# A change to a kernel

A Trainium2 kernel in raw Bass. Each change is traced through the code before it is run; then its result is given, and at the end why.

## The inputs

From the reference program:

~~~python
D_MODEL = 1024
BATCH = 1
SEQ = 256
DEPTH = 1
DEC_BATCH = 8
DEC_SEQ = 4
PAST_LEN = 2048
PAGE_SIZE = 128
ML_H = 4
ML_DK = 128
ML_DV = 128
ML_W = ML_H * ML_DV
MLSTM_CHUNK = 64
GD_H = 4
GD_DK = 128
GD_DV = 128
GD_W = GD_H * GD_DV
GD_CONV_CH = 2 * GD_H * GD_DK + GD_W
CONV_W = 4
GDN_CHUNK = 64
XA_H = 4
XA_DH = 128
XA_W = XA_H * XA_DH
MEM_LEN = 256
N_GROUPS = 4
EXPERTS_PER_GROUP = 4
N_EXPERTS = N_GROUPS * EXPERTS_PER_GROUP
TOP_K_IN_GROUP = 2
D_EXPERT = 512
EPS = 1e-6
IN_SIZES = (ML_H * ML_DK, ML_H * ML_DK, ML_W, ML_H, ML_H, ML_W,
            GD_CONV_CH, GD_H, GD_H, GD_W,
            XA_W,
            D_MODEL, D_MODEL, D_MODEL)
N_IN = sum(IN_SIZES)
kernel_name = 'hybrid_mlstm_gdn_memxattn_hmoe_step'
~~~

The reference program's inputs, by name, type and shape:

~~~text
x_prompt: float32 [1, 256, 1024]
x_sample: float32 [8, 4, 1024]
mem_prompt: float32 [1, 256, 1024]
cache_mem_k: float32 [1, 8, 256, 4, 128]
cache_mem_v: float32 [1, 8, 256, 4, 128]
state_mlstm_C: float32 [1, 8, 4, 128, 128]
state_mlstm_n: float32 [1, 8, 4, 128]
state_mlstm_m: float32 [1, 8, 4]
state_gdn_S: float32 [1, 8, 4, 128, 128]
state_gdn_conv: float32 [1, 8, 3, 1536]
norm_mix: float32 [1, 1024]
w_in: float32 [1, 1024, 7696]
b_igate: float32 [1, 4]
b_fgate: float32 [1, 4]
mlstm_norm: float32 [1, 512]
conv_w: float32 [1, 4, 1536]
a_log: float32 [1, 4]
dt_bias: float32 [1, 4]
gdn_norm: float32 [1, 128]
mem_norm: float32 [1, 1024]
w_mem_kv: float32 [1, 1024, 1024]
w_br_mlstm: float32 [1, 512, 1024]
w_br_gdn: float32 [1, 512, 1024]
w_br_xattn: float32 [1, 512, 1024]
w_out: float32 [1, 1024, 1024]
norm_ffn: float32 [1, 1024]
w_router_group: float32 [1, 1024, 4]
b_router_group: float32 [1, 4]
w_router_expert: float32 [1, 1024, 16]
b_router_expert: float32 [1, 16]
w_exp_gate: float32 [1, 16, 1024, 512]
w_exp_up: float32 [1, 16, 1024, 512]
w_exp_down: float32 [1, 16, 512, 1024]
final_norm: float32 [1024]
~~~

## The kernel

This version passes the check below. Parts that the changes do not touch are left out, as marked.

~~~python
from contextlib import ExitStack
import numpy as np
import concourse.bass as bass
from concourse import mybir
F32 = mybir.dt.float32
I32 = mybir.dt.int32
ALU = mybir.AluOpType
ACT = mybir.ActivationFunctionType
AX = mybir.AxisListType
D = 1024
KD = D // 128
SEQ, NB, DS = 256, 8, 4
NS = NB * DS
T = SEQ + NS
TILES = [(0, 128), (128, 128), (SEQ, NS)]
# ... lines 16 to 25 left out
G, EG = 4, 4
E = G * EG
SLOTS = 64
EPS = 1e-6
NEG = -1e30
RING, UNIT = 6, 4096
# ... lines 32 to 34 left out
ARENA, SMALL = 19056, 1620
# ... lines 36 to 46 left out
C_ID, C_NEGP, C_NEGS, C_LVL = 0, 128, 256, 288
# ... lines 48 to 52 left out
C_FIRST = C_TRI + 128
C_N = C_FIRST + 3 * EG
C_RST = C_N
C_Z = C_RST + T
C_ALL = C_Z + D
NONE = 4096.0
PASS_STEPS, POOL_TICKS = 15, 16
def constants():
# ... lines 61 to 77 left out
    t[:, C_FIRST:C_FIRST + 3 * EG] = np.arange(3 * EG) % EG != 0
# ... lines 79 to 81 left out
def build(nc, a, out):
# ... lines 83 to 108 left out
    def place(start, *shape):
        n = int(np.prod(shape[1:]))
        assert start + n <= ARENA, (start, shape)
        v = arena[0:shape[0], start:start + n]
        if len(shape) == 3:
            v = v.rearrange("p (a b) -> p a b", b=shape[2])
        if len(shape) == 4:
            v = v.rearrange("p (a b c) -> p a b c", b=shape[2], c=shape[3])
        return v, start + n
# ... lines 118 to 141 left out
    ring_full = [sem(f"ring_full{s}") for s in range(RING + 2)]
# ... lines 143 to 161 left out
    def sg(name):
        if name not in S:
            S[name] = sem(name)
        return S[name]
# ... lines 166 to 182 left out
    xin, p = place(5828, 128, 5, D)
    memT, p = place(p, 128, KD, MEM)
    junk, p = place(p, 128, D)
# ... lines 186 to 268 left out
    kds = cst[:, C_SEL:C_SEL + DH]
    vn_stack = cst[:, C_LVL:C_LVL + DH]
    vns = cst[0:NS, C_LVL + 256:C_LVL + 256 + W]
    Ss[0], q = spare(S0_, 128, NB, DH)
    Ss[1], q = spare(q, 128, NB, DH)
    Ss[2], q = spare(0, 128, NB, DH)
    Ss[3], q = spare(q, 128, NB, DH)
    x2, p = place(ARENA - 3 * D, 128, 3, D)
    sid = ctx.enter_context(nc.sbuf_tensor("sid", [128, 6], mybir.dt.uint32))
    xrows = nc.dram_tensor("moe_in", (E * SLOTS, D), F32, kind="Internal").ap()
    zrows = nc.dram_tensor("moe_out", ((E - EG) * SLOTS, D), F32, kind="Internal").ap()
    hT_flat = hT[:, :, :].rearrange("p a b -> p (a b)")
    PAIR_STEP = B1
    h2p, p = place(B0, 128, 3, D)
    assert p <= PAIR_STEP
    x2T = hT[:, :, :]
    hg, p = place(M0, 128, KD, 4 * SLOTS)
    assert PAIR_STEP + UNIT <= M0 and p <= ARENA - 3 * D
# ... lines 287 to 292 stand in the diff
              place(PAIR_STEP + UNIT, NS, EG * SLOTS)[0]]
    assert B0 + 3 * D + EG * SLOTS <= PAIR_STEP and PAIR_STEP + UNIT + EG * SLOTS <= M0
    yrows = ring[:, 2:4, :].rearrange("p a b -> p (a b)")[:, 0:3 * D].rearrange("p (t n) -> p t n", t=3)
    scaled = [xg[0][:, 0:512], xg[0][:, 512:1024], xg[1][:, 0:512]]
    gfin = cst[:, C_LVL + 512:C_LVL + 512 + D]
    assert C_LVL + 512 + D <= C_BCOL
    outp = [hT_flat[:, D:2 * D], brT[2][:, :, :].rearrange("p a b -> p (a b)")[:, 0:D]]
    actb = brT[0][:, :, :].rearrange("p a b -> p (a b)")[:, 512:1024].rearrange("p (a b) -> p a b", a=2)
    actT = [brT[0][:, :, :].rearrange("p a b -> p (a b)")[:, 256 * j:256 * j + 256] for j in range(2)]
    actT += [cst[:, C_LVL + 256 * j:C_LVL + 256 * j + 256] for j in range(2)]
    OUT_ORDER = ((0, 0), (0, 1), (2, 0), (2, 1), (1, 0), (1, 1))
    LAST_ORDER = (2, 0, 1)
    route = brT[1][:, :, :].rearrange("p a b -> p (a b)")
    sel = route[:, 0:6 * E].rearrange("p (t k e) -> p t k e", t=3, k=2)
    prod = route[:, 6 * E:12 * E].rearrange("p (t k e) -> p t k e", t=3, k=2)
    slot0, rank2, past, sidf, w_in_pass, w_low = (route[:, 12 * E + 8 * j:12 * E + 8 * j + 6] for j in range(6))
    ea = route[:, 256:768].rearrange("p (a b) -> p a b", a=2)
    FIRST_PAIRS = 2
    pick = [route[:, 768:768 + 6 * SLOTS].rearrange("p (t n) -> p t n", t=3),
            place(UNIT + D, 128, 3, 2 * SLOTS)[0]][0:FIRST_PAIRS]
# ... lines 313 to 322 left out
    not_in = tiny(128, 3, EG)[:, :, 0:2 * FIRST_PAIRS]
    first_rank = tiny(128, 3, EG)[:, :, 0:2 * FIRST_PAIRS]
# ... lines 325 to 354 left out
    for kind, j, n in (("br", 0, 0), ("gate", 0, 0), ("gate", 0, 1), ("gate", 2, 0), ("br", 2, 0), ("gate", 2, 1),
# ... lines 356 to 359 left out
        else:
            units.append((("gate", j, n), cols_of(w_in, O_GATE + j * D + n * 512)))
# ... lines 362 to 369 left out
    def unit_ready(name):
        n = unit_no[name]
        return ring_full[UNIT_SLOT[n]], 16 * UNIT_SLOT[0:n + 1].count(UNIT_SLOT[n])
# ... lines 373 to 375 left out
    GROUP += [("aT", e, 2) for e in range(4)] + [("dn", j, 3 + j % 2) for j in range(4)]
# ... lines 377 to 391 left out
    PAIR_SLOTS = [6, 2, 4, 0]
    NPAIR = len(PAIR_SLOTS)
    slot_before = [max((n for n in range(NU) if UNIT_SLOT[n] == s_), default=-1) for s_ in range(8)]
    def pair_no(kind, e, g):
        return 6 * g + G_PAIRS[g].index(("gu", e) if kind in "gu" else ("d", e // 2))
    def gslot(kind, e, g):
        return PAIR_SLOTS[pair_no(kind, e, g) % NPAIR] + ((kind == "u") if kind in "gu" else e % 2)
    def gunits(s_):
        if s_ < RING:
            return ring[:, s_:s_ + 2, :]
# ... lines 402 to 404 left out
    def gunit(kind, e, g):
        s_ = gslot(kind, e, g)
        return ring[:, s_, :] if s_ < RING else arena[:, (s_ - RING) * PAIR_STEP:(s_ - RING) * PAIR_STEP + UNIT]
    def pair_rows(rows, pr_, g):
        r = SLOTS * (EG * g + 2 * pr_)
# ... lines 410 to 412 left out
    def gready(kind, e, p, g):
        s_ = gslot(kind, e, g)
        before = UNIT_SLOT.count(s_)
        return ring_full[s_], p * (16 * 6 * G // NPAIR) + 16 * (before + pair_no(kind, e, g) // NPAIR + 1)
# ... lines 417 to 428 left out
    def lmoved(kind, j, p):
        b, n = l_order(kind, j, p)
        return free[b], n + 1
    def tokens_use(pr_, nn, t):
        return ("ys", pr_) if t == 2 else (("y", pr_, nn), t)
# ... lines 434 to 439 left out
    def gfilled(kind, j, p, g):
        b, n = g_order(kind, j, p, g)
        return full[b], n + 1
    def gtaken(kind, j, p, g):
        b, n = g_order(kind, j, p, g)
        return free[b], n
    def moved(kind, j, p, g):
        b, n = g_order(kind, j, p, g)
        return free[b], n + 1
    def gbank(kind, j):
        return PS[:, g_uses[(kind, j)][0], :]
    def gfull(kind, j):
        return full[g_uses[(kind, j)][0]]
    def gfree(kind, j):
        return free[g_uses[(kind, j)][0]]
    FILL = [[[0], [1], [2], [3], [4]], [[5], [6], [7], [], [8]]]
    GATES = [(j, c) for j in (0, 2) for c in range(KD)] + [(1, c) for c in range(6)]
    BRANCHES = [(j, c) for j in (0, 2) for c in range(KD)]
    PART_AT = [{"caches": "GGG", "raw": "G", "turned": "GG", "forms": "B", "KK": "GGGG", "X0": "B", "X1": "G", "Y1": "G", "X2": "G", "Y2": "G", "X3": "B",
                "Y3": "G", "X4": "G", "Y4": "G", "X5": "G", "Y5": "B", "wT": "GG", "vn0": "GGB", "vn1": "GGGGB",
                "hb": "GGGGGGGG"},
               {"raw": "B", "forms": "GG", "KK": "GG", "X0": "B", "X1": "G", "Y1": "G", "X2": "G", "Y2": "G", "X3": "B",
                "Y3": "G", "X4": "G", "Y4": "G", "X5": "G", "Y5": "B", "wT": "GG", "vn0": "BGG", "vn1": "BGGGGB",
# ... lines 463 to 469 stand in the diff
        g, b = done["G"], done["B"]
        while g < 4 * len(GATES) or b < len(BRANCHES):
            for part in "GGGGB":
                if part == "G" and g < 4 * len(GATES):
                    order.append(part)
                    g += 1
                if part == "B" and b < min(len(BRANCHES), g // 4):
                    order.append(part)
                    b += 1
        return order
    block = ctx.enter_context(nc.Block())
    @block.tensor
    def _(pe):
        def use(name, b):
            uses[name] = (b, count[b])
            if count[b]:
                pe.wait_ge(free[b], count[b])
# ... lines 487 to 833 left out
        def branch(j, c, b=7):
# ... lines 835 to 837 left out
            for k in range(H):
                ins = pe.matmul(o[:, 0:T], unit(("br", j))[:, D * k + 128 * c:D * k + 128 * c + 128], brT[j][:, k, :],
# ... lines 840 to 1010 left out
        for which in rest_of(parts_done):
# ... lines 1012 to 1032 left out
        def turn_x2(t, hf):
# ... lines 1034 to 1036 left out
            for c in range(4):
                ins = pe.transpose(o[:, c * n:(c + 1) * n], x2[0:n, t, 512 * hf + 128 * c:512 * hf + 128 * c + 128],
# ... lines 1039 to 1102 left out
        def turn_slots(pr_, p, g):
            picked = g == 0 and isinstance(p, int)
            if not picked:
                pe.wait_ge(*((sg(f"xg{pr_}"), 16 * (3 * p + g)) if g else (sg(f"xf{pr_}"), 16 * p)))
            for hf in range(2):
                if picked:
                    pe.wait_ge(*taken(("pick", pr_, hf)))
                pe.wait_ge(*gtaken("xT", 2 * pr_ + hf, p, g))
                o = gbank("xT", 2 * pr_ + hf)
                for c in range(4):
                    ins = pe.transpose(o[:, 128 * c:128 * c + 128],
                                       xg[pr_][:, 512 * hf + 128 * c:512 * hf + 128 * c + 128], ident)
                ins.then_inc(gfull("xT", 2 * pr_ + hf), 1)
        def last_group(p):
            g = G - 1
            gate_up(0, p, g)
            turn_weights(p)
            gate_up(1, p, g)
            turn_act(0, p, g)
            turn_act(1, p, g)
            if BUSY:
                stay_busy(BUSY, p)
            down(0, p, g)
# ... lines 1126 to 1134 stand in the diff
            to_samples(1, p)
            to_tokens(1, 1, p)
        def group(p, g):
            if g == G - 1:
                last_group(p)
                return
            if g == 0 and isinstance(p, int):
                pick_rows(0)
            if g == 0:
                turn_slots(0, p, 0)
            for e in range(EG):
                gate_up(e, p, g)
                if e == 0 and g == 0 and isinstance(p, int):
                    pick_rows(1)
                if e == 1 and g == 0:
                    turn_slots(1, p, 0)
                if e == 1 and g < G - 1:
                    turn_slots(0, p, g + 1)
                if e == 2:
                    turn_act(0, p, g)
                    turn_act(1, p, g)
                if e == 3 and g < G - 1:
                    turn_slots(1, p, g + 1)
            turn_act(2, p, g)
            down(0, p, g)
            turn_act(3, p, g)
# ... lines 1161 to 1169 left out
        def to_tokens(pr_, nn, p):
            pe.wait_ge(*lmoved("pT", pr_, p))
            pe.wait_ge(*moved("dn", 2 * pr_ + nn, p, G - 1))
            for t in range(2):
                t0, n = TILES[t]
                pe.wait_ge(*ltaken(("y", pr_, nn), t, p))
                pe.matmul(lbank(("y", pr_, nn), t)[0:n, :], turned_w[pr_][:, t0:t0 + n],
                          outp[pr_][:, 512 * nn:512 * nn + 512], start=True, stop=True) \
                    .then_inc(lfull(("y", pr_, nn), t), 1)
        def to_samples(pr_, p):
            pe.wait_ge(*lmoved("pT", pr_, p))
            for nn in range(2):
                pe.wait_ge(*moved("dn", 2 * pr_ + nn, p, G - 1))
            pe.wait_ge(*ltaken("ys", pr_, p))
            for c in range(4):
                ins = pe.matmul(lbank("ys", pr_)[NS * c:NS * c + NS, 0:256], turned_w[pr_][:, SEQ:T],
                                outp[pr_][:, 256 * c:256 * c + 256], start=True, stop=True)
            ins.then_inc(lfull("ys", pr_), 1)
        def stay_busy(n, p):
            pe.wait_ge(*gtaken("dn", 0, p, G - 1))
# ... lines 1190 to 1203 stand in the diff
                                    start=(k == 0), stop=(k == KD - 1))
                if (g, e, k) == (0, 0, KD // 2 - 1) and isinstance(p, int):
                    ins.then_inc(sg("half_read"), 1)
            ins.then_inc(gfull("gu", e), 1)
        def turn_act(e, p, g):
            pe.wait_ge(sg("act"), (4 * p + g) * 4 + (e + 1))
            pe.wait_ge(*gtaken("aT", e, p, g))
            o = gbank("aT", e)
            for c in range(2):
                ins = pe.transpose(o[:, 128 * c:128 * c + 128],
                                   actb[:, e % 2, :].rearrange("p (n c) -> p c n", c=2)[:, c, :], ident)
            ins.then_inc(gfull("aT", e), 1)
        def last_down(p):
            g = G - 1
            pe.wait_ge(sg("d_half"), 32 * (p + 1))
            for nn in range(2):
                pe.wait_ge(*gtaken("dn", 2 + nn, p, g))
            for hf in range(2):
                if hf:
                    for x in range(2):
                        pe.wait_ge(*gready("d", 2 + x, p, g))
                for nn in range(2):
                    for cc in range(2):
                        c = 2 * hf + cc
                        for x in range(2):
                            w = gunit("d", 2 + x, g)[:, D * c + 512 * nn:D * c + 512 * nn + 512]
                            ins = pe.matmul(gbank("dn", 2 + nn)[64 * x:64 * x + 64, :],
                                            actT[2 + x][:, 128 * cc + 64 * hf:128 * cc + 64 * hf + 64], w,
                                            start=(c == 0), stop=(c == 3), skip_group_check=True)
                    if hf:
                        ins.then_inc(gfull("dn", 2 + nn), 1)
        def down(pr_, p, g):
# ... lines 1236 to 1240 left out
            for nn in range(2):
                for x in range(2):
                    pe.wait_ge(*gready("d", 2 * pr_ + x, p, g))
                if (g, pr_) == (0, 0) and isinstance(p, int):
                    pe.wait_ge(sg("d_first"), 32)
                pe.wait_ge(*gtaken("dn", 2 * pr_ + nn, p, g))
                o = gbank("dn", 2 * pr_ + nn)
                for c in range(4):
                    hf, cc = c // 2, c % 2
                    for x in range(2):
                        w = gunit("d", 2 * pr_ + x, g)[:, D * c + 512 * nn:D * c + 512 * nn + 512]
# ... lines 1252 to 1254 left out
                ins.then_inc(gfull("dn", 2 * pr_ + nn), 1)
# ... lines 1256 to 1264 left out
    def _(sp):
        def load_unit(n, name, src):
            sp.dma_start(unit(name).rearrange("p (c n) -> p c n", c=src.shape[1]), src) \
                .then_inc(ring_full[UNIT_SLOT[n]], 16)
        sp.dma_start(ident, a["table"][:, C_ID:C_ID + 128]).then_inc(sg("id_in"), 16)
        for j in (3, 4):
            sp.dma_start(xin[:, j, :], a["mem_prompt"][0, 128 * (j - 3):128 * (j - 2), :]).then_inc(sg(f"xin{j}"), 16)
        for k in range(0, KD, 2):
            sp.dma_start(unit("kvK")[:, 512 * k:512 * k + 1024].rearrange("p (c n) -> p c n", c=2),
                         units[0][1][:, k:k + 2, :]).then_inc(ring_full[0] if k == 6 else sg(f"kvK{k // 2}"), 16)
        for j, (t0, n) in enumerate(TILES):
            x = a["x_prompt"][0, t0:t0 + n, :] if j < 2 else a["x_sample"].rearrange("b s d -> (b s) d")
            sp.dma_start(xin[0:n, j, :], x).then_inc(sg(f"xin{j}"), 16)
        load_unit(1, *units[1])
        sp.dma_start(cst[:, C_NEGP:C_N], a["table"][:, C_NEGP:C_N]).then_inc(sg("cst_in"), 16)
        sp.dma_start(wg[:, :, 0:8], w_in[:, O_IF:O_IF + 8].rearrange("(c p) n -> p c n", p=128)) \
            .then_inc(sg("wg_in"), 16)
        sp.dma_start(wg[:, :, 8:16], w_in[:, O_GAB:O_GAB + 8].rearrange("(c p) n -> p c n", p=128)) \
            .then_inc(sg("wg_in"), 16)
        zrow = a["table"][:, C_Z:C_Z + D].unsqueeze(1)
        def last_reader(q, p):
# ... lines 1286 to 1291 stand in the diff
            kind, e = G_PAIRS[g][j]
            s_ = PAIR_SLOTS[q % NPAIR]
            if first and q == NPAIR:
                sp.wait_ge(sg("half_read"), 1)
                for ex in range(2):
                    sp.dma_start(gunit("d", ex, 0)[:, 0:2 * D], down_rows(a["w_exp_down"][0, ex], 0)) \
                        .then_inc(sg("d_first"), 16)
                sp.wait_ge(*last_reader(0, p))
                for ex in range(2):
                    sp.dma_start(gunit("d", ex, 0)[:, 2 * D:4 * D], down_rows(a["w_exp_down"][0, ex], 1)) \
                        .then_inc(ring_full[gslot("d", ex, 0)], 16)
                return
            if q >= NPAIR:
                sp.wait_ge(*last_reader(q - NPAIR, p))
            elif not first and s_ == 2:
# ... lines 1307 to 1312 stand in the diff
                sp.wait_ge(*filled(("hbT", 2)))
                sp.wait_ge(sg("kv_out"), 32)
            else:
                for x in (s_, s_ + 1):
                    sp.wait_ge(*filled(unit_last[units[slot_before[x]][0]]))
            for kd_, ex in ((("g", e), ("u", e)) if kind == "gu" else (("d", 2 * e), ("d", 2 * e + 1))):
                if first and (q, kd_) == (0, "u"):
                    sp.wait_ge(sg("mixed"), KD)
                w = a[{"g": "w_exp_gate", "u": "w_exp_up", "d": "w_exp_down"}[kd_]][0, EG * g + ex]
                dst = gunit(kd_, ex, g)
                if q == 6 * G - 1:
                    sp.dma_start(dst[:, 0:2 * D], down_rows(w, 0)).then_inc(sg("d_half"), 16)
                elif kd_ == "d":
# ... lines 1326 to 1331 stand in the diff
            if q == NPAIR - 1:
# ... lines 1333 to 1338 stand in the diff
                        .then_inc(ring_full[gslot("d", ex, g)], 16)
        def load_pairs(p):
            for q in range(6 * G):
                load_pair(q, p)
        for n, (name, src) in enumerate(units[2:], 2):
            if unit_before(n) is not None:
                sp.wait_ge(*filled(unit_last[units[unit_before(n)][0]]))
            if name == ("gate", 2, 0):
                sp.wait_ge(*filled("hcsT"))
            load_unit(n, name, src)
            if unit_no["gout"] <= n < unit_no["gout"] + 2:
                r = 512 * (n - unit_no["gout"])
                sp.dma_start(xrows[r:r + 512, :].rearrange("(p c) n -> p c n", p=128), bc(zrow, 128, 4, D)) \
                    .then_inc(sg("zeroed"), 16)
        load_pairs(0)
        sp.wait_ge(sg("flag"), 1)
        most = sp.value_load(flag[0:1, 0:1], min_val=0, max_val=T)
        with sp.If(most > SLOTS):
# ... lines 1357 to 1370 left out
    def _(pool):
        small_in = sg("small_in")
        for dst, src in ((bias4[:, 0:1], a["b_igate"][0]), (bias4[:, 1:2], a["b_fgate"][0]),
                         (bias4[:, 2:3], a["dt_bias"][0]), (bias4[:, 3:4], a["a_log"][0])):
            pool.dma_start(dst, src.rearrange("(n a) -> n a", a=1)).then_inc(small_in, 16)
# ... lines 1376 to 1413 left out
        def value_rows(b):
            dst, done = (Vb[b], sg(f"Vb{b}")) if b < 4 else (Kb[b - 4], sg(f"Kb{b - 4}"))
            pool.dma_start(dst, a["cache_mem_v"][0, b].rearrange("(c p) h d -> p c (h d)", p=128)).then_inc(done, 16)
# ... lines 1417 to 1454 left out
        for t, (t0, n) in enumerate(TILES):
            x = a["x_prompt"][0, t0:t0 + n, :] if t < 2 else a["x_sample"].rearrange("b s d -> (b s) d")
            pool.dma_start(x2[0:n, t, :], x).then_inc(sg("x2_in"), 16)
        for h in range(H):
            pool.wait_ge(sg("Ssd"), h + 1)
            pool.dma_start(out["S_s"][0, :, h].rearrange("b k v -> k b v"), Ss[h]).then_inc(sg("Ss_out"), 16)
        pool.dma_start(gfin, a["final_norm"].partition_broadcast(128)).then_inc(sg("gfin_in"), 16)
        ticks = [0]
        def waited(p):
            if not isinstance(p, int):
                pool.wait_ge(sg("tick"), POOL_TICKS * (p - 1) + (ticks[0] + 1))
                pool.tensor_tensor(tick, ident[0:1, 0:1], ident[0:1, 0:1], ALU.mult).then_inc(sg("tick"), 1)
                ticks[0] += 1
        def scatter_rows():
            for t, (t0, n) in enumerate(TILES):
                for k in range(2):
                    pool.indirect_dma_start(xrows, bass.IndirectOffsetOnAxis(sid[0:n, 2 * t + k:2 * t + k + 1], 0),
                                            h2p[0:n, t, :], None, bounds_check=E * SLOTS - 1, oob_is_err=False) \
                        .then_inc(sg("x_out"), 16)
        def gather_rows(p):
            for pr_ in range(2):
# ... lines 1476 to 1489 stand in the diff
        def slots_group(p, g):
            if g == 0:
                pool.wait_ge(sg("x_out"), 96 * (p + 1))
                for pr_ in range(2):
                    pool.wait_ge(*gfilled("xT", 2 * pr_ + 1, p, 0))
                    read_slots(pr_, p, 1)
            for pr_ in range(2):
                if g + 2 < G:
                    pool.wait_ge(*gfilled("xT", 2 * pr_ + 1, p, g + 1))
                    read_slots(pr_, p, g + 2)
            if g == G - 1:
# ... lines 1501 to 1506 stand in the diff
                    pool.wait_ge(*moved("dn", 2 * pr_ + nn, p, g))
                waited(p)
                pool.dma_start(pair_rows(zrows, pr_, g), outp[pr_]).then_inc(sg(f"z_out{pr_}"), 16)
        pool.memset(tick, 0.0).then_inc(sg("tick"), 1)
        pool.wait_ge(sg("zeroed"), 32)
        pool.wait_ge(sg("h2p"), 3)
        pool.wait_ge(sg("sid"), 1)
        scatter_rows()
        for g in range(G):
            slots_group(0, g)
        pool.wait_ge(sg("flag"), 1)
        most = pool.value_load(flag[0:1, 0:1], min_val=0, max_val=T)
        with pool.If(most > SLOTS):
            with pool.Fori(1, PASSES) as p:
                pool.wait_ge(sg("sid"), p + 1)
                waited(p)
                scatter_rows()
# ... lines 1524 to 1526 left out
        for s, n in (("Ss_out", 16 * H), ("kv_out", 32), ("memk_out", 32), ("m_out", 32), ("n_out", 32), ("tail_out", 32),
                     ("gfin_in", 16), ("wr_in", 32)):
            pool.wait_ge(sg(s), n)
    @block.scalar
    def _(act):
# ... lines 1532 to 1541 left out
        for i, j in enumerate((3, 4, 0, 1, 2)):
# ... lines 1543 to 1545 left out
            astep(run(rstd[0:n, j:j + 1], ss[0:n, j:j + 1], ACT.Ln, scale=1.0 / D, bias=EPS))
# ... lines 1547 to 1713 left out
        def gate_sigma(j, c):
            act.wait_ge(*filled(("mg", j, c)))
            if j == 1 and c < 6:
                dst = late_sig[:, c, :]
            else:
                if ring_uses[0] >= 2:
                    act.wait_ge(sg("sig_read"), ring_uses[0] - 1)
                dst = sig[:, ring_uses[0] % 2, :]
                ring_uses[0] += 1
            run(dst, bank_of(("mg", j, c))[:, 0:T], ACT.Tanh, scale=0.5).then_inc(freed(("mg", j, c)), 1)
# ... lines 1724 to 1802 left out
        for which in rest_of({"G": parts_done["G"], "B": len(BRANCHES)}):
# ... lines 1804 to 1806 left out
        def rms_x2(t, n, where):
            astep(run(where[0:n, :], x2[0:n, t, :], ACT.Square, accum_out=rst[0:n, t:t + 1]))
            astep(run(rst[0:n, t:t + 1], rst[0:n, t:t + 1], ACT.Ln, scale=1.0 / D, bias=EPS))
            run(rst[0:n, t:t + 1], rst[0:n, t:t + 1], ACT.Exp, scale=-0.5).then_inc(sg("rst"), 1)
        act.preload_act_table_set("natural_log_exp_and_others")
        for i, t in enumerate((0, 2, 1)):
# ... lines 1813 to 1815 left out
            rms_x2(t, n, xg[0])
            act.wait_ge(sg("rst"), i + 1)
            act.mul(h2p[0:n, t, :].rearrange("p (c f) -> p f c", c=KD), x2[0:n, t, :].rearrange("p (f c) -> p f c", c=KD),
# ... lines 1819 to 1829 left out
        def picked_out(pr_):
            for hf in range(2):
                copy_out(("pick", pr_, hf), xg[pr_][:, 512 * hf:512 * hf + 512], bank_of(("pick", pr_, hf)))
        picked_out(0)
        def group(p, g):
            it = 4 * p + g
            def half_sigmoid(e):
                act.wait_ge(*gfilled("gu", e, p, g))
                act.wait_ge(sg("ea_free"), it * 4 + (e + 1))
                run(ea[:, e % 2, :], gbank("gu", e)[:, 0:256], ACT.Tanh, scale=0.5).then_inc(sg("ea"), 1)
            def act_out(e):
                act.wait_ge(*gfilled("aT", e, p, g))
                if g or not isinstance(p, int):
                    act.wait_ge(*gfilled("dn", 2 * (e // 2) + 1, p, g - 1))
                run(actT[e], gbank("aT", e)[:, 0:256], ACT.Copy).then_inc(gfree("aT", e), 1)
            def down_out(pr_):
                act.wait_ge(*gfilled("dn", 2 * pr_, p, g))
                if g:
                    act.wait_ge(*z_written(pr_, p, g))
                elif not isinstance(p, int):
                    act.wait_ge(*lfilled(("y", 0, 1), LAST_ORDER[-1], p - 1))
                run(outp[pr_][:, 0:512], gbank("dn", 2 * pr_), ACT.Copy).then_inc(gfree("dn", 2 * pr_), 1)
# ... lines 1852 to 1854 left out
            def norm(i, t):
                n = TILES[t][1]
                act.wait_ge(*lmoved(*tokens_use(1, 1, t), p))
                run(yrows[0:n, t, 0:512], x2[0:n, t, 512:1024], ACT.Square, accum_out=half_ss2[0:n, t:t + 1]) \
# ... lines 1859 to 1861 left out
                run(rst[0:n, t:t + 1], half_ss2[0:n, t:t + 1], ACT.Ln, scale=1.0 / D, bias=half_bias[0:n, t:t + 1]) \
# ... lines 1863 to 1865 left out
            def first_out(t, done):
                n = TILES[t][1]
                act.wait_ge(sg("last_rst"), 3 * p + done)
                act.wait_ge(sg("scaled"), 2 * p + (done - 1))
                act.mul(yrows[0:n, t, 0:512], scaled[t][0:n, :], rst[0:n, t:t + 1]).then_inc(sg("y_first"), 1)
            if g < G - 1:
                half_sigmoid(0)
                if g == 0 and isinstance(p, int):
                    picked_out(1)
                for e in (1, 2):
                    half_sigmoid(e)
                act_out(0)
                act_out(1)
                half_sigmoid(3)
                act_out(2)
                down_out(0)
                act_out(3)
                down_out(1)
            else:
                half_sigmoid(0)
                weights_out(0)
                weights_out(1)
                half_sigmoid(1)
                act_out(0)
# ... lines 1890 to 1897 stand in the diff
                act.wait_ge(*gfilled("dn", 3, p, g))
                run(outp[1][:, 512:1024], gbank("dn", 3), ACT.Copy).then_inc(gfree("dn", 3), 1)
                for t in range(3):
                    n = TILES[t][1]
                    act.wait_ge(*lmoved(*tokens_use(1, 0, t), p))
                    ins = run(yrows[0:n, t, 512:1024], x2[0:n, t, 0:512], ACT.Square, accum_out=half_ss[0:n, t:t + 1])
                    ins.then_inc(sg("half_ss"), 1)
                for i, t in enumerate(LAST_ORDER):
                    norm(i, t)
                first_out(0, 2)
                first_out(1, 3)
        for g in range(G):
            group(0, g)
        act.wait_ge(sg("flag"), 1)
        most = act.value_load(flag[0:1, 0:1], min_val=0, max_val=T)
        with act.If(most > SLOTS):
            with act.Fori(1, PASSES) as p:
                act.preload_act_table_set("exp_and_others")
# ... lines 1916 to 1918 left out
    def _(dve):
        tt, ts, stt = dve.tensor_tensor, dve.tensor_scalar, dve.scalar_tensor_tensor
# ... lines 1921 to 1928 left out
        for j in (3, 4, 0, 1, 2):
# ... lines 1930 to 1937 left out
            for hf in range(2):
                g0 = (V_MEM if j > 2 else V_MIX) + 4 * hf
                dst = memT[:, 4 * hf:4 * hf + 4, 128 * (j - 3):128 * (j - 2)] if j > 2 else \
                    hT[:, 4 * hf:4 * hf + 4, TILES[j][0]:TILES[j][0] + n]
                dve.wait_ge(*filled(("xT", j, hf)))
                tt(dst, bank_of(("xT", j, hf))[:, 0:4 * n].rearrange("p (c l) -> p c l", c=4),
# ... lines 1944 to 1953 left out
        stt(ROW_E, ROW_Z, -1.0, ROW_Z, ALU.mult, ALU.min).then_inc(sg("rowZ"), 1)
# ... lines 1955 to 1959 left out
        dstep(stt(ROW_F, ROW_Z[:, 0, :], 0.0, ROW_E[:, 0, :], ALU.min, ALU.subtract))
        dstep(stt(ROW_A, ROW_Z[:, 1, :], 0.0, ROW_E[:, 1, :], ALU.max, ALU.add))
# ... lines 1962 to 2034 left out
        def conv_tap(g, j):
            if j == 0:
                dve.wait_ge(*taken(("cv", 4 * g + 3)))
            for c in range(4 * g, 4 * g + 4):
# ... lines 2039 to 2042 left out
                stt(op_, xp, w, op_, ALU.mult, ALU.add)
                ins = stt(os_, xs, w, os_, ALU.mult, ALU.add)
# ... lines 2045 to 2060 left out
        for t, (t0, n) in enumerate(TILES):
# ... lines 2062 to 2087 left out
            def update(t, c):
                ch = 2 * t + c
                for g in range(2):
# ... lines 2091 to 2093 left out
                    for h in (2 * g, 2 * g + 1):
                        u = bank_of(("Cu", t, c, g))[:, (h % 2) * DA:(h % 2 + 1) * DA]
                        ins = stt(Cp[:, h, :], Cp[:, h, :], dec[:, h, ch:ch + 1], u, ALU.mult, ALU.add)
# ... lines 2097 to 2107 left out
            else:
# ... lines 2109 to 2119 left out
                for g, (b0, b1) in enumerate(STATE_BATCHES):
                    for h in range(H):
                        dve.wait_ge(*filled(("Cs", h, g)))
                        for b in range(b0, b1):
                            u = bank_of(("Cs", h, g))[:, (b - b0) * DA:(b - b0 + 1) * DA]
                            ins = stt(Cs[:, h, b, :], Cs[:, h, b, :], dec[:, h, 4 + b:5 + b], u, ALU.mult, ALU.add)
# ... lines 2126 to 2149 left out
            dstep(stt(hs4[0:n, 1, :], hs4[0:n, 0, :], -1.0, hs4[0:n, 0, :], ALU.mult, ALU.max))
# ... lines 2151 to 2167 left out
        def gate_out(t):
            n = TILES[t][1]
            dve.wait_ge(sg("gout_e"), t + 1)
            stt(gout[0:n, t, :], gtmp[0:n, :], 1.0, gout[0:n, t, :], ALU.add, ALU.mult).then_inc(sg("gout_d"), 1)
# ... lines 2172 to 2219 left out
        def merge_out(j, c):
# ... lines 2221 to 2228 left out
            dst = s if j else mixed[:, c, :]
            stt(dst, s, 1.0, o, ALU.add, ALU.mult).then_inc(freed(("mb", j, c)), 1)
# ... lines 2231 to 2233 left out
            elif j == 2:
# ... lines 2235 to 2249 left out
        def states_out(g):
            for h in range(H):
                dve.wait_ge(*filled(("So2", h, g)))
                for b in range(4 * g, 4 * g + 4):
                    ins = stt(Ss[h][:, b, :], Ss[h][:, b, :], gl[:, h, 4 + b:5 + b],
# ... lines 2255 to 2285 left out
        for t, (t0, n) in enumerate(TILES):
# ... lines 2287 to 2364 left out
            if t < 2:
                part_at(t, "wT")
                for c in range(2):
# ... lines 2368 to 2371 left out
                    for h in range(H):
                        hv = slice(128 * h, 128 * h + 128)
                        ins = stt(Sp[:, hv], Sp[:, hv], gl[:, h, ch:ch + 1], bank_of(("So", t, c))[:, hv],
# ... lines 2375 to 2381 left out
            else:
                brow = bc(cst[:, C_BROW:C_BROW + NB * n].rearrange("p (b l) -> p b l", b=NB).unsqueeze(1),
                          128, H, NB, n)
                masked = lambda dst, src: tt(dst, bc(src[:, 0:H * n].rearrange("p (h l) -> p h l", h=H).unsqueeze(2),
# ... lines 2386 to 2396 left out
        for which in rest_of(parts_done):
# ... lines 2398 to 2404 left out
        def add_out(t, nn):
            name = (("out", nn), t)
            dve.wait_ge(*filled(name))
            if t < 2:
                xx = x2[:, t, 512 * nn:512 * nn + 512]
                ins = stt(xx, bank_of(name), 0.5, xx, ALU.mult, ALU.add)
            else:
                for c in range(4):
                    xx = x2[0:NS, t, 512 * nn + 128 * c:512 * nn + 128 * c + 128]
                    ins = stt(xx, bank_of(name)[NS * c:NS * c + NS, 0:128], 0.5, xx, ALU.mult, ALU.add)
# ... lines 2415 to 2437 left out
        for t, (t0, n) in enumerate(TILES):
            ins = stt(LG[0:n, t, :], bank_of("lg")[0:n, 20 * t:20 * t + 20], rst[0:n, t:t + 1], brb[0:n, :],
# ... lines 2440 to 2442 left out
        first = cst[:, C_FIRST:C_FIRST + 3 * EG]
        flat = lambda x: x.rearrange("p t e -> p (t e)")
        w4 = lambda x: bc(x.unsqueeze(2), 128, 3, 4)
        def best(o, x, m):
            dstep(dve.tensor_reduce(m, x, AX.X, ALU.max))
            dstep(tt(oh2, x, w4(m), ALU.is_equal))
            dstep(dve.tensor_tensor_scan(le12, first, flat(oh2), 0.0, ALU.mult, ALU.add))
            dstep(stt(flat(o), le12, 1.0, flat(oh2), ALU.is_equal, ALU.mult))
# ... lines 2451 to 2455 left out
        chosen = bc(oh.unsqueeze(3), 128, 3, G, EG)
# ... lines 2457 to 2459 left out
        dstep(stt(lesel, oh1, NEG, lesel, ALU.mult, ALU.add))
# ... lines 2461 to 2463 left out
        tt(by_group(msk), bc(oh2.unsqueeze(2), 128, 3, G, EG), chosen, ALU.mult).then_inc(sg("msk"), 1)
        for k, o in enumerate((oh1, oh3)):
            ins = tt(sel[:, :, k, :].rearrange("p t (g e) -> p t g e", g=G), bc(o.unsqueeze(2), 128, 3, G, EG), chosen,
# ... lines 2467 to 2472 left out
        def slot_ids(p, step):
            step(ts(past, rank2, float(SLOTS), NONE, ALU.is_ge, ALU.mult))
            if not isinstance(p, int):
                step(ts(sidf, rank2, 0.0, NONE, ALU.is_lt, ALU.mult))
                step(tt(past, past, sidf, ALU.add))
            step(tt(sidf, rank2, slot0, ALU.add))
            tt(sid[:, :], sidf, past, ALU.add).then_inc(sg("sid"), 1)
        def pass_weights(step):
# ... lines 2481 to 2483 left out
            step(ins)
# ... lines 2485 to 2487 left out
            step(ins)
            step(stt(w_low, slot0, float((E - EG) * SLOTS), w_in_pass, ALU.is_lt, ALU.mult))
# ... lines 2490 to 2516 left out
        dstep(tt(rt1[:, 7, :], rt1[:, 6, :], rt1[:, 5, :], ALU.mult))
        pass_weights(dstep)
        mark(sg("ea_free"), 2)
        def last_choices():
            by_choice = rt1[:, 6:8, :].rearrange("p k t -> p t k")
            last_sel = sel[:, :, :, E - EG:E]
            lp = prod[:, :, :, 0:EG]
            dstep(tt(lp, last_sel, bc(by_choice.unsqueeze(3), 128, 3, 2, EG), ALU.mult))
            dstep(tt(last_cmb, lp[:, :, 0, :], lp[:, :, 1, :], ALU.add))
            dstep(ts(last_rank, msk[:, :, E - EG:E], 0.0, NONE, ALU.is_equal, ALU.mult))
            dstep(tt(last_rank, last_rank, rkm[:, :, E - EG:E], ALU.add))
        def last_weights():
            for t, (t0, n) in enumerate(TILES):
                for e in range(EG):
                    ins = ts(last_w[t][0:n, SLOTS * e:SLOTS * e + SLOTS], cst[0:n, C_IOTA:C_IOTA + SLOTS],
                             last_rank[0:n, t, e:e + 1], last_cmb[0:n, t, e:e + 1], ALU.is_equal, ALU.mult)
            ins.then_inc(sg("last_w"), 1)
        def add_rows(i, p, step):
            t = LAST_ORDER[i]
            n = TILES[t][1]
# ... lines 2537 to 2545 stand in the diff
            xx = x2[0:n, t, 512 * nn:512 * nn + 512]
            dve.wait_ge(*lfilled(("y", pr_, nn), t, p))
            if pr_:
                dve.wait_ge(*lmoved(("y", 0, nn), t, p))
            tt(xx, xx, lbank(("y", pr_, nn), t)[0:n, :], ALU.add).then_inc(lfree(("y", pr_, nn), t), 1)
        def add_samples(pr_, p):
            dve.wait_ge(*lfilled("ys", pr_, p))
            if pr_:
                dve.wait_ge(*lmoved("ys", 0, p))
            for c in range(4):
# ... lines 2556 to 2565 stand in the diff
                dve.wait_ge(*gfilled("xT", j, p, g))
                tt(hg[:, 4 * hf:4 * hf + 4, 128 * pr_:128 * pr_ + 128], gbank("xT", j).rearrange("p (c l) -> p c l", c=4),
                   bc(gffn[:, 4 * hf:4 * hf + 4].unsqueeze(2), 128, 4, 128), ALU.mult).then_inc(gfree("xT", j), 1)
        def down_out(pr_, p, g):
            dve.wait_ge(*gfilled("dn", 2 * pr_ + 1, p, g))
            if g or not isinstance(p, int):
                dve.wait_ge(*z_written(pr_, p, g))
            cp(outp[pr_][:, 512:1024], gbank("dn", 2 * pr_ + 1)).then_inc(gfree("dn", 2 * pr_ + 1), 1)
        def group(p, g, step):
            it = 4 * p + g
            if g == 0:
                if isinstance(p, int):
                    dve.wait_ge(sg("tail_out"), 32)
                slots_out(0, p, 0)
            if g == 1:
                if isinstance(p, int):
                    last_choices()
                    dve.wait_ge(sg("gfin_in"), 16)
                last_weights()
            for e in range(EG):
                ee, ab = ea[:, e % 2, :], actb[:, e % 2, :]
                dve.wait_ge(sg("ea"), it * 4 + (e + 1))
                stt(ee, ee, 1.0, gbank("gu", e)[:, 0:256], ALU.add, ALU.mult).then_inc(sg("silu"), 1)
                dve.wait_ge(sg("silu"), it * 4 + (e + 1))
                if e >= 2:
                    dve.wait_ge(*gfilled("aT", e - 2, p, g))
                stt(ab, ee, 0.5, gbank("gu", e)[:, 256:512], ALU.mult, ALU.mult).then_inc(sg("act"), 1)
                dve.wait_ge(sg("act"), it * 4 + (e + 1))
                mark(gfree("gu", e), 1)
                mark(sg("ea_free"), 1)
                if e == 0 and g == 0:
                    slots_out(1, p, 0)
                if e % 2 and g < G - 1:
                    slots_out(e // 2, p, g + 1)
                if (e, g) == (1, G - 1):
                    down_out(0, p, g)
                    add_rows(0, p, step)
# ... lines 2603 to 2614 stand in the diff
            else:
# ... lines 2616 to 2624 stand in the diff
                dve.wait_ge(sg("last_rst"), 3 * p + 1)
                stt(yrows[0:NS, 2, :], x2[0:NS, 2, :], rst[0:NS, 2:3], gfin[0:NS, :], ALU.mult, ALU.mult) \
                    .then_inc(sg("y"), 1)
                for t in range(2):
                    dve.wait_ge(sg("last_rst"), 3 * p + (t + 2))
                    stt(yrows[:, t, 512:1024], x2[:, t, 512:1024], rst[:, t:t + 1], gfin[:, 512:1024],
                        ALU.mult, ALU.mult).then_inc(sg("y"), 1)
                dve.wait_ge(sg("y_first"), 2 * p + 2)
                mark(sg("passed"), 1)
        for g in range(G):
            group(0, g, dstep)
        dve.wait_ge(sg("flag"), 1)
        most = dve.value_load(flag[0:1, 0:1], min_val=0, max_val=T)
        with dve.If(most > SLOTS):
            with dve.Fori(1, PASSES) as p:
                done = [0]
                def pass_step(ins):
                    done[0] += 1
# ... lines 2643 to 2652 left out
_OUTS = [("y_prompt", (1, SEQ, D)), ("y_sample", (NB, DS, D)),
# ... lines 2654 to 2674 left out
~~~

## The check

Each version is built for the chip and then run in the instruction-level simulator with its race detector on. The run must end, and the outputs must be finite and agree with the reference within bounds. A version can fail by a data race, a semaphore race, a deadlock, NaN or inf, wrong values, a read of memory that it has not written, or a refusal by the build. The simulator fills memory that was never written with NaN and refuses most reads of bytes that still belong to an earlier tile. The race detector takes semaphore waits and drains, with what follows from them, as order. Queue order serves between TensorE's matmuls and transposes, except in the row-tile case below; on another engine it does not order a compute instruction's write after an earlier compute instruction's read, whatever the distance. It also counts as data races, when nothing orders them, two engines on one PSUM bank and 32-partition quadrant, reads included; two matmuls from different row tiles of one tiling mode into one bank and quadrant; and two Pool instructions in which different Q7 cores both read or both write the same 16 partitions, the cores being counted from each operand's start partition. A wait on an engine's compute instruction covers its earlier compute instructions. Most reads of SBUF or PSUM bytes last written under another tensor's name are refused, padding included.

## Change 1, to the kernel above

~~~diff
--- before.py
+++ after.py
@@ -287,6 +287,7 @@
     xg0, p = place(UNIT, 128, D)
     assert p <= B0
     xg = [xg0, hT_flat[:, 0:D]]
+    back = [xg] + [[place(2 * D * j + D * k, 128, D)[0] for k in range(2)] for j in range(2)]
     turned_w = [place(UNIT + D + T * j, 128, T)[0] for j in range(2)]
     assert UNIT + D + 2 * T <= B0
     last_w = [hT_flat[:, 2 * D:2 * D + EG * SLOTS], place(B0 + 3 * D, 128, EG * SLOTS)[0],
@@ -463,7 +464,7 @@
                 "hb": "GGGGGGGG"},
                {"raw": "B", "forms": "GG", "KK": "GG", "X0": "B", "X1": "GG", "Y1": "GG", "wT": "B", "vn": "GGGG",
                 "hb": "GGGGGGGG"}]
-    BUSY = 3
+    BUSY = 1
     STATE_BATCHES = ((0, 3), (3, 6), (6, 8))
     def rest_of(done):
         order = []
@@ -1126,9 +1127,8 @@
             to_tokens(0, 0, p)
             to_samples(0, p)
             gate_up(2, p, g)
+            gate_up(3, p, g)
             to_tokens(0, 1, p)
-            gate_up(3, p, g)
-            turn_act(2, p, g)
             turn_act(3, p, g)
             down(1, p, g)
             to_tokens(1, 0, p)
@@ -1190,14 +1190,22 @@
             for _ in range(n):
                 pe.matmul(gbank("dn", 0), ident, cst[:, 0:512], start=True, stop=True)
         def gate_up(e, p, g):
-            pe.wait_ge(*gready("g", e, p, g))
-            pe.wait_ge(*gready("u", e, p, g))
+            halved = (e, g) == (EG - 1, G - 1)
+            if halved:
+                pe.wait_ge(sg("gu_half"), 32 * (p + 1))
+            else:
+                pe.wait_ge(*gready("g", e, p, g))
+                pe.wait_ge(*gready("u", e, p, g))
             pe.wait_ge(*gtaken("gu", e, p, g))
             o = gbank("gu", e)
             w = gunits(gslot("g", e, g))
             for k in range(KD):
                 if e % 2 == 0 and k % 4 == 0:
                     pe.wait_ge(*moved("xT", e + k // 4, p, g))
+                if halved and k == KD // 2:
+                    turn_act(2, p, g)
+                    pe.wait_ge(*gready("g", e, p, g))
+                    pe.wait_ge(*gready("u", e, p, g))
                 for hf in range(2):
                     ins = pe.matmul(o[64 * hf:64 * hf + 64, :], hg[:, k, 64 * e:64 * e + 64],
                                     w[:, :, 512 * k + 256 * hf:512 * k + 256 * hf + 256],
@@ -1286,6 +1294,8 @@
             g, j = divmod(q, 6)
             kind, e = G_PAIRS[g][j]
             return gfilled("gu", e, p, g) if kind == "gu" else gfilled("dn", 2 * e + 1, p, g)
+        def gu_rows(dst, half):
+            return dst.rearrange("p (c n) -> p c n", c=KD)[:, KD // 2 * half:KD // 2 * (half + 1), :]
         def load_pair(q, p):
             first = isinstance(p, int)
             g, j = divmod(q, 6)
@@ -1307,6 +1317,8 @@
                 sp.wait_ge(sg("passed"), p)
             elif not first:
                 sp.wait_ge(*last_reader(q - NPAIR + 6 * G, p - 1))
+                if s_ == 6:
+                    sp.wait_ge(sg("rows_added"), 3 * p)
             elif s_ == 4:
                 sp.wait_ge(sg("Ss_out"), 16 * H)
             elif s_ == 6:
@@ -1326,6 +1338,9 @@
                     sp.dma_start(dst.rearrange("p (h m) -> p h m", h=2),
                                  w.rearrange("(h p c) n -> p h (c n)", h=2, c=2)) \
                         .then_inc(ring_full[gslot(kd_, ex, g)], 16)
+                elif q == 6 * G - 2:
+                    sp.dma_start(gu_rows(dst, 0), w.rearrange("(p c) n -> p c n", p=128)[:, 0:KD // 2, :]) \
+                        .then_inc(sg("gu_half"), 16)
                 else:
                     sp.dma_start(dst.rearrange("p (c n) -> p c n", c=8), w.rearrange("(p c) n -> p c n", p=128)) \
                         .then_inc(ring_full[gslot(kd_, ex, g)], 16)
@@ -1333,6 +1348,11 @@
                 sp.wait_ge(sg("x_out"), 96 * (p + 1))
                 for pr_ in range(FIRST_PAIRS if first else 0, 2):
                     sp.dma_start(xg[pr_], pair_rows(xrows, pr_, 0)).then_inc(sg(f"xf{pr_}"), 16)
+            if q == 6 * G - 2:
+                for kd_ in ("g", "u"):
+                    w = a[{"g": "w_exp_gate", "u": "w_exp_up"}[kd_]][0, EG * g + e]
+                    sp.dma_start(gu_rows(gunit(kd_, e, g), 1), w.rearrange("(p c) n -> p c n", p=128)[:, KD // 2:, :]) \
+                        .then_inc(ring_full[gslot(kd_, e, g)], 16)
             if q == 6 * G - 1:
                 for ex in (2, 3):
                     sp.dma_start(gunit("d", ex, g)[:, 2 * D:4 * D], down_rows(a["w_exp_down"][0, EG * g + ex], 1)) \
@@ -1476,14 +1496,22 @@
                 pool.wait_ge(*gfilled("xT", 2 * pr_ + 1, p, G - 1))
             for i, t in enumerate(LAST_ORDER):
                 n = TILES[t][1]
-                if i or not isinstance(p, int):
-                    pool.wait_ge(sg("rows_added"), 3 * p + i)
+                if i == 1:
+                    pool.wait_ge(*gfilled("dn", 1, p, G - 1))
+                elif i == 0 and not isinstance(p, int):
+                    pool.wait_ge(sg("rows_added"), 3 * p)
                 waited(p)
                 for k in range(2):
-                    pool.indirect_dma_start(xg[k][0:n, :], None, zrows,
+                    pool.indirect_dma_start(back[i][k][0:n, :], None, zrows,
                                             bass.IndirectOffsetOnAxis(sid[0:n, 2 * t + k:2 * t + k + 1], 0),
                                             bounds_check=(E - EG) * SLOTS - 1, oob_is_err=False) \
                         .then_inc(sg("rows_in"), 16)
+        def scale_first(p):
+            pool.wait_ge(sg("gfin_in"), 16)
+            pool.wait_ge(sg("rows_added"), 3 * p + 3)
+            for t in range(2):
+                pool.wait_ge(*lmoved(("y", 1, 0), t, p))
+                pool.tensor_tensor(scaled[t], x2[:, t, 0:512], gfin[:, 0:512], ALU.mult).then_inc(sg("scaled"), 1)
         def read_slots(pr_, p, g):
             waited(p)
             pool.dma_start(xg[pr_], pair_rows(xrows, pr_, g)).then_inc(sg(f"xg{pr_}"), 16)
@@ -1501,6 +1529,7 @@
                 for pr_ in range(2):
                     pool.wait_ge(sg(f"z_out{pr_}"), Z_SIGNALS[pr_] * (p + 1))
                 gather_rows(p)
+                scale_first(p)
                 return
             for pr_ in range(2):
                 for nn in range(2):
@@ -1890,8 +1919,8 @@
                 act_out(1)
                 down_out(0)
                 half_sigmoid(2)
+                act_out(2)
                 half_sigmoid(3)
-                act_out(2)
                 act_out(3)
                 act.preload_act_table_set("natural_log_exp_and_others")
                 down_out(1)
@@ -2537,9 +2566,9 @@
             dve.wait_ge(sg("rows_in"), 96 * p + 32 * (i + 1))
             xx = x2[0:n, t, :]
             if i:
-                dve.wait_ge(*lmoved(*tokens_use(0, 1, t), p))
+                dve.wait_ge(*lmoved(*tokens_use(0, 0, t), p))
             for k in range(2):
-                step(stt(xx, xg[k][0:n, :], w_low[0:n, 2 * t + k:2 * t + k + 1], xx, ALU.mult, ALU.add))
+                step(stt(xx, back[i][k][0:n, :], w_low[0:n, 2 * t + k:2 * t + k + 1], xx, ALU.mult, ALU.add))
             mark(sg("rows_added"), 1)
         def add_tokens(pr_, nn, t, p):
             n = TILES[t][1]
@@ -2556,10 +2585,6 @@
                 xx = x2[0:NS, 2, 256 * c:256 * c + 256]
                 ins = stt(xx, lbank("ys", pr_)[NS * c:NS * c + NS, 0:256], 1.0, xx, ALU.mult, ALU.add)
             ins.then_inc(lfree("ys", pr_), 1)
-        def scale_first(t, p):
-            n = TILES[t][1]
-            dve.wait_ge(*lmoved(("y", 1, 0), t, p))
-            tt(scaled[t][0:n, :], x2[0:n, t, 0:512], gfin[0:n, 0:512], ALU.mult).then_inc(sg("scaled"), 1)
         def slots_out(pr_, p, g):
             for hf in range(2):
                 j = 2 * pr_ + hf
@@ -2603,12 +2628,12 @@
                     add_tokens(0, 0, 0, p)
                     add_tokens(0, 0, 1, p)
                     add_samples(0, p)
+                    add_rows(1, p, step)
                 if (e, g) == (2, G - 1):
+                    add_rows(2, p, step)
+                if (e, g) == (3, G - 1):
                     add_tokens(0, 1, 0, p)
                     add_tokens(0, 1, 1, p)
-                    add_rows(1, p, step)
-                if (e, g) == (3, G - 1):
-                    add_rows(2, p, step)
             if g < G - 1:
                 down_out(0, p, g)
                 down_out(1, p, g)
@@ -2616,9 +2641,7 @@
                 add_tokens(1, 0, 0, p)
                 add_tokens(1, 0, 1, p)
                 add_samples(1, p)
-                scale_first(0, p)
                 add_tokens(1, 1, 0, p)
-                scale_first(1, p)
                 dve.wait_ge(sg("half_ss"), 3 * p + 3)
                 ts(half_bias, half_ss, 1.0 / D, EPS, ALU.mult, ALU.add).then_inc(sg("half_bias"), 1)
                 add_tokens(1, 1, 1, p)
~~~

### Trace

1. The diff in order:
- `back` adds arena views 0..4096 for i = 1, 2; `back[0]` is `xg`.
- `BUSY` goes from 3 to 1.
- In `last_group`, `gate_up(3)` comes before `to_tokens(0, 1)`, and `turn_act(2)` moves inside `gate_up(3)`.
- `gate_up` gets a half wait on `gu_half` for e = 3, g = 3.
- `gu_rows` is new. `load_pair(22)` is split in two halves, and slot 6 gains a `rows_added` wait in later passes.
- `gather_rows` writes `back[i][k]`. Its per-i `rows_added` waits go; i = 1 waits for bank fill `dn 1`.
- `scale_first` moves from DVE to Pool.
- ACT runs `act_out(2)` before `half_sigmoid(3)`.
- DVE `add_rows` reads `back[i][k]`, waits on `tokens_use(0, 0, t)`, and moves earlier.

2. Place of `back`. i = 1 uses 0..1024 and 1024..2048; i = 2 uses 2048..3072 and 3072..4096. `gunit` gives slot 6 as arena 0..4096, so the views overlay one weight unit exactly. `PAIR_SLOTS` is [6, 2, 4, 0], so slot 6 is filled by q = 0, 4, ..., 20. For q = 20, g = 3 and j = 2. Special cases q = 22 and 23 are gate/up 3 and down 1. `G_PAIRS` itself is left out; with the PE order gate_up 0, 1, down 0, gate_up 2, q = 20 fits the pair of down 0. Then its last PE read is the one that fills `dn 1`, which Pool waits for before i = 1. i = 2 follows on that queue and needs no more for this hazard.

3. Contents under skipped rows. `oob_is_err=False` leaves rows unwritten for indices at or above 768. Does NaN stay there? The region holds full weight data, written under the same arena tensor, and `w_low` is 0 for such rows. Finite times zero adds nothing. `xg` held slot rows, as before.

4. Reuse in a later pass. `load_pair(0, p)` goes to the `elif not first` arm, which now waits `rows_added` for `3 * p`. Each pass marks three times, so this covers both reads of `back[1]` and `back[2]` in the pass before. The slot-6 overwrite is ordered.

5. Split load. For q = 22 two DMAs put 32 on `gu_half`, and the wait is `32 * (p + 1)`: both first halves, full count. The second halves put 16 on each `ring_full`, the same total as one whole load, so `gready` keeps its numbers. `gu_rows` takes c = 0..3 and then 4..7 of the same `(p c) n` split. k = 0..3 read only the first half; at k = 4 the waits for the second stand. No wait on `ring_full` for this pair is passed by first-half data, since that half signals elsewhere.

6. `turn_act(2)` inside the open group of `gu 3`. It needs `act` at `4*it + 3`. DVE produces that after `ea` 3 and `aT 0`; `half_sigmoid(2)` precedes `act_out(2)` on ACT, and `aT 0` was filled before. DVE's e = 1 block now holds `add_rows(1)`, which needs the gather behind `dn 1`; PE filled `dn 1` in `down(0)`, with no need of that DVE block. No cycle appears. `aT` uses bank 2 by `GROUP`; the bank of `gu 3` and the token banks are in left-out lines, so the bank counts after the swap cannot be fully formed.

7. `scale_first` on Pool. Inputs `x2` and `gfin` and outputs `xg[0]` are SBUF, legal for GpSimd. `x2` columns 0..511 are last written by `add_tokens(1, 0, t)`, covered by `lmoved`, and `rows_added` at `3p + 3` covers `add_rows`. That same wait covers DVE's read of `xg[0]` before `scaled` overwrites it. `first_out(0, 2)` waits `scaled` 2p + 1 and `first_out(1, 3)` waits 2p + 2, matching t = 0, 1. In the next pass, `passed` follows `y_first`, and `load_pair(1)` waits on it before the SP refill of `xg`. Both Pool operations start at partition 0, so each core keeps its own partitions. Closed.

8. DVE order. `add_rows(1)` handles t = 0 and `add_rows(2)` t = 1. Their `x2` halves 0..511 come after `lmoved` of `("y", 0, 0), t`; halves 512..1023 are touched by `add_tokens(0, 1, t)` only at e = 3, after the stepped adds. Step counts and Pool ticks per pass are unchanged (three `waited` calls in the gather).

9. The count on `rows_in`. Each i issues two gathers of 16, and all six use one semaphore. DVE waits `96 * p + 32 * (i + 1)`: 32, 64, 96 for p = 0. Before the change, Pool waited `rows_added` for `3p + i` ahead of trip i. `rows_added` 1 comes after DVE passed 32, so at most one i was in flight and each threshold was the full total issued. What separates them now? Between i = 0 and i = 1 stands only `gfilled("dn", 1, p, G - 1)`, a PE increment. PE's `down(0)` does not depend on `rows_in`, and DVE's `add_rows(0)` may still be waiting. Between i = 1 and i = 2 there is nothing at all in pass 0, where `waited` does nothing.

10. By hand, p = 0. Pool issues A0, A1 (i = 0), PE fills `dn 1`, then Pool issues B0, B1, C0, C1. DVE's wait for 32 should mean A0 and A1. It is also met by A0 and B0, or by increments of single engines spread over A, B and C. DVE's wait for 64 should mean A and B, yet 16 each from A0, A1, B0 and C0 meet it, with B1 missing. `stt(xx, back[1][1]...)` would then read while B1 still writes.

11. Does the Pool queue order those completions? The Trainium skill's DMA page says that even DMAs on one engine and queue are not ordered in completion, and that nothing orders them across the 16 engines. It also warns that two DMAs in flight sharing a semaphore let a lower threshold pass through the later one's increments. Issue order on Pool therefore does not rescue the 32 or the 64. Only 96 is safe.

12. Could another edge close it? `step` and `rows_added` come after the wait, not before the issues. The `z_out` waits order earlier stores only. `waited(p)` in later passes waits for the tick of the preceding pass and orders no gather's landing. No printed line closes it. It is present for i = 1 against i = 2 on every schedule, since all four are issued back to back.

13. Weighing. The reuse of slot 6, the half loads and Pool scaling hold on the printed lines. The fault is the removed per-trip `rows_added` wait: intermediate waits on `rows_in` can be met by increments of different gathers. The unordered read of `back` follows from this same semaphore ambiguity. The expected first report is a semaphore race on `rows_in`; a data-race report on `xg` or `back` is the second possibility.

Verdict before the run: it fails with a semaphore race (chance of passing: 9 in 100).

### Result

The version failed with a semaphore race.

~~~text
SemaphoreRace: DVE (I-7286) waits for semaphore $219 rows_in >= 32, which can be met by Pool (I-4698) (incremented it to 16), Pool (I-4701) (incremented it to 32) and also by Pool (I-4711) (incremented it to 80), Pool (I-4714) (incremented it to 96): on hardware the wait may pass after either.
~~~

## Trying a fix

Steps 9 and 10 found this: DVE I-7286 is the `rows_in >= 32` wait of `add_rows(0)`; Pool I-4698 and I-4701 are A0 and A1, and I-4711 and I-4714, reaching 80 and 96, are C0 and C1. Each trip needs a count of its own; restoring the `rows_added` waits would undo the early gathers.

~~~diff
--- before.py
+++ after.py
@@ -1506,5 +1506,5 @@
                                             bass.IndirectOffsetOnAxis(sid[0:n, 2 * t + k:2 * t + k + 1], 0),
                                             bounds_check=(E - EG) * SLOTS - 1, oob_is_err=False) \
-                        .then_inc(sg("rows_in"), 16)
+                        .then_inc(sg(f"rows_in{i}"), 16)
         def scale_first(p):
             pool.wait_ge(sg("gfin_in"), 16)
@@ -2564,5 +2564,5 @@
             t = LAST_ORDER[i]
             n = TILES[t][1]
-            dve.wait_ge(sg("rows_in"), 96 * p + 32 * (i + 1))
+            dve.wait_ge(sg(f"rows_in{i}"), 32 * (p + 1))
             xx = x2[0:n, t, :]
             if i:
~~~

Each semaphore now gets exactly 32 per pass, so 32 * (p + 1) means both gathers of that trip. The next pass issues them only after Pool has seen `rows_added` at 3 * p, which follows all three DVE waits. Two more semaphores are needed, against $219 in the message and 256 on the core. A left-out wait on `rows_in`, or the bank counts that step 6 left open, could still fail; both seem less likely than a pass. Chance of passing: 82 in 100.

The patched version passed the check.

The pass confirms that one semaphore per trip clears the race and that the check finds no second fault behind it; the patched version was not run on a chip. The patch cures the fault: each DVE wait now counts the two gathers of its own trip. It adds no order between trips and keeps the early gathers, at the cost of two more semaphores.

## Why change 1 failed

The deciding rule stands in the Trainium skill's page on DMA: DMAs in flight that share a semaphore can fill each other's count, and an intermediate value does not tell which bytes have landed. In the passing kernel `pool.wait_ge(sg("rows_added"), 3 * p + i)` held each later trip until DVE had passed the preceding wait, so every threshold was the whole total issued so far.

By that page a chip would be harmed too: `stt` could read rows of `back` that have not landed (not run).

The trace in hindsight. The forecast was right. Step 9 decided it, with step 11 supplying the ordering rule. One clause of step 12 is false: in later passes `waited(p)` waits for `POOL_TICKS * (p - 1) + (ticks[0] + 1)`, which is the total after the tick just before it on Pool, usually in the same pass, not the tick of the preceding pass. Its conclusion stands, because that tick orders no gather's landing.

Step 2 guessed that q = 20 is the pair of down 0, since `G_PAIRS` is left out, and step 6 left the banks of `gu 3` and the tokens open. The failing result does not settle those. The patched version keeps the same overlay, the slot-6 wait on `rows_added` that step 4 relied on, the half loads, the PE order and Pool `scale_first`, so the check found no fault in them together. The read of `back` before landing, which step 13 ties to the same ambiguity, is removed in it by the per-trip semaphores.

To carry over. When a change lets more DMAs be in flight by removing a wait between them, check each partial threshold on the semaphore they share: every increment that the wait does not count must be ordered after the wait, or after the increments that it counts. Where neither holds, restore such an order or give the trips semaphores of their own.
